# A change to a kernel

A Trainium2 kernel in raw Bass. Each change is traced through the code before it is run; then its result is given, and at the end why.

## The inputs

From the reference program:

~~~python
D_MODEL = 2048
BATCH = 1
SEQ = 512
DEPTH = 1
GRID_W = 64
CTX_LEN = 256
Q_BLOCK = 128
HEAD_DIM = 128
BRANCH_W = 512
N_BRANCHES = 4
MIX_W = N_BRANCHES * BRANCH_W
A_HEADS = 4
A_KV_HEADS = 2
B_HEADS = 4
NA_KH = 8
NA_KW = 16
C_HEADS = 4
C_KV_HEADS = 2
WINDOW = 128
D_HEADS = 4
MLA_KV_RANK = 512
MLA_NOPE = 128
MLA_ROPE = 64
MLA_V = 128
MLA_QK = MLA_NOPE + MLA_ROPE
ROPE_THETA = 10000.0
EPS = 1e-6
IN_SPLITS = (
    A_HEADS * HEAD_DIM, A_KV_HEADS * HEAD_DIM, A_KV_HEADS * HEAD_DIM, BRANCH_W,
    B_HEADS * HEAD_DIM, B_HEADS * HEAD_DIM, B_HEADS * HEAD_DIM, BRANCH_W,
    C_HEADS * HEAD_DIM, C_KV_HEADS * HEAD_DIM, C_KV_HEADS * HEAD_DIM, BRANCH_W,
    D_HEADS * MLA_QK, MLA_KV_RANK, MLA_ROPE, BRANCH_W,
)
IN_COLS = sum(IN_SPLITS)
DEPTH_2 = 2
POOL_WINDOWS = (2, 4, 8, 16)
POOL_GROUPS = len(POOL_WINDOWS)
POOL_WIDTH = D_MODEL // 2
POOL_GC = POOL_WIDTH // POOL_GROUPS
DSA_HEADS = 16
DSA_HEAD_DIM = 64
DSA_WIDTH = DSA_HEADS * DSA_HEAD_DIM
def setup_inputs(seed=0):
    out = dict(first_inputs(seed))
    for name, value in second_inputs(seed + 1).items():
        if name != "x":
            out[name + "_2"] = value
    return out
def setup_inputs(seed=0):
    import zlib
    import numpy as np
    out = dict(_drawn_inputs(seed))
    spreads = {}
    factors = {'ctx': 4.438,
     'norm_g': 8.0,
     'b_ada': 8.0,
     'a_q_g': 8.0,
     'a_k_g': 8.0,
     'b_q_g': 8.0,
     'b_k_g': 8.0,
     'b_rpb': 8.0,
     'c_q_g': 8.0,
     'c_k_g': 8.0,
     'c_sink': 8.0,
     'd_q_g': 8.0,
     'd_k_g': 8.0,
     'd_kv_g': 8.0,
     'd_w_uk': 7.342,
     'even_norm_2': 4.371,
     'even_pool_scale_2': 8.0,
     'even_q_gain_2': 8.0,
     'even_k_gain_2': 8.0,
     'odd_norm_2': 8.0,
     'odd_q_gain_2': 8.0,
     'odd_k_gain_2': 8.0,
     'odd_sinks_2': 50.979}
    for name, (base, spread) in spreads.items():
        noise = np.random.default_rng([zlib.crc32(name.encode()), seed]).standard_normal(out[name].shape)
        drawn = base * np.exp(spread * noise) if base else spread * noise
        out[name] = jnp.asarray(drawn.astype(out[name].dtype))
    for name, factor in factors.items():
        out[name] = (out[name] * factor).astype(out[name].dtype)
    return out
~~~

## The kernel

This version passes the check below. Parts that the changes do not touch are left out, as marked.

~~~python
from contextlib import ExitStack
import numpy as np
import concourse.bass as bass
from concourse import mybir
F32 = mybir.dt.float32
F32R = mybir.dt.float32r
ALU = mybir.AluOpType
ACT = mybir.ActivationFunctionType
AX = mybir.AxisListType.X
P = 128
D = 2048
KT = D // P
HALF = KT // 2
SEQ, CTX = 512, 256
TOK = SEQ + CTX
# ... lines 16 to 19 left out
HEAD = 128
NOPE, ROPE = 128, 64
# ... lines 22 to 45 left out
def shape_constants():
    t = {}
    t["ident"] = np.eye(P, dtype=np.float32)
    t["ones"] = np.ones((P, P), np.float32)
# ... lines 50 to 56 stand in the diff
    row, col = (tok // GRID_W).astype(np.float32), (tok % GRID_W).astype(np.float32)
    for name, rot in (("rope_a", HEAD), ("rope_d", ROPE)):
        n = rot // 4
        inv = (np.float32(10000.0) ** (-np.arange(n, dtype=np.float32) / np.float32(n))).astype(np.float32)
# ... lines 61 to 68 stand in the diff
    for i, n in enumerate(dist):
        n = int(max(n, 0))
        if n < NBUCKET // 2:
# ... lines 72 to 77 left out
    t["onehot"] = (np.arange(NBUCKET)[:, None] == bucket[None, :]).astype(np.float32)
    causal = np.where(dist >= 0, 0.0, NEG)
    window = np.where((dist >= 0) & (dist < P), 0.0, NEG)[NDIST - NDIST_W:]
    t["dist_mask"] = np.tile(np.concatenate([causal, window])[None], (BIAS_HEADS, 1)).astype(np.float32)
    p, j = np.arange(P)[:, None], np.arange(3 * P)[None, :]
    win = np.where(np.abs(p + P - j) <= P, 0.0, NEG)
    qc, kc = (np.arange(P) % GRID_W)[:, None], np.arange(GRID_W)[None, :]
    cs = np.clip(qc - 8, 0, GRID_W - 16)
    colm = np.where((kc >= cs) & (kc < cs + 16), 0.0, NEG)
    inv = np.stack([1.0 / np.minimum(np.arange(16) + 1, w) for w in POOL_WINDOWS])
    t["masks"] = np.concatenate([win, np.zeros((P, CTX)), colm], axis=1).astype(np.float32)
    t["tri"] = np.where(np.arange(P)[None, :] <= np.arange(P)[:, None], 0.0, NEG).astype(np.float32)
    t["inv_count"] = np.tile(inv.reshape(1, -1), (P, 1)).astype(np.float32)
    return t
class Group:
    def __init__(self, kind, n=SEQ, gain=None, rotate=False, ones="ones", per=HEAD, dst=None, j=0, width=P,
                 layer=0):
        self.kind, self.n, self.gain, self.rotate, self.ones, self.per = kind, n, gain, rotate, ones, per
# ... lines 96 to 102 stand in the diff
        self.t = self.y = self.hooks = self.rounds = self.gate_before = 0
def spans(n):
    return [(0, min(n, 512))] + ([(512, n)] if n > 512 else [])
def keys(mixer, qt):
    return TOK if mixer != "c" else CTX + P * (3 if 0 < qt < QT - 1 else 2)
class Links:
# ... lines 109 to 113 left out
    def wait(self):
        self.eng.wait_ge(self.sem, self.n)
    def link(self, ins):
# ... lines 117 to 123 stand in the diff
    def group(kind, w, col, **kw):
        G = Group(kind, **kw)
        G.js = G.j % 2
        G.split = kind not in ("kn", "vn")
        G.src = (w, col) if w else None
        if G.split:
            G.g = count["g"]
            count["g"] += 1
        if w:
            G.r, G.rs = count["r"], count["r"] % 2
            count["r"] += 1
# ... lines 135 to 139 left out
        G.c, G.cs = count["c"], count["c"] % 2
        count["c"] += 1
        G.acc_free = acc_free[G.c - 2] if G.c >= 2 else None
        if kind in ("norm", "qn", "kn", "ckv"):
            G.norm = count["norm"]
            if kind != "ckv" or G.j == 3:
                count["norm"] += 1
        if kind in ("norm", "qn", "kn", "ckv", "plain"):
            G.stage = count["stage"]
            count["stage"] += 1
# ... lines 150 to 158 stand in the diff
            G.silu = count["silu"]
            count["silu"] += 1
        if kind == "block":
            acc_free.append(("raw_out", 8))
            return G
        if kind in ("copy", "qr", "kr", "vn", "kn"):
            G.copy = count["copy"]
            count["copy"] += 1
        if kind in ("kn", "vn"):
            G.fp32 = count["fp32"]
            count["fp32"] += 1
        acc_free.append({"norm": ("xn_done", G.norm + 1),
                         "qn": ("xn_done", G.norm + 1),
                         "ckv": ("staged", G.stage + 1),
                         "plain": ("staged", G.stage + 1),
                         "silu": ("silu_done", G.silu + 1)}.get(kind, ("copied", G.copy + 1)))
        return G
    late = []
    def after(kind, w, col, j, layer=0, dst=None, gain=None, hooks=(), rounds=0):
        G = Group(kind, gain=gain, dst=dst, j=j, layer=layer)
        G.js, G.src, G.phase = j % 2, (w, col), 2
        G.t, G.g, G.r, G.c = len(late), count["g"], count["r"], count["c"]
        G.rs, G.cs = G.r % 2, G.c % 2
        for n in "grc":
            count[n] += 1
        G.raw_free, G.acc_free = raw_free[G.r - 2], acc_free[G.c - 2]
        G.dmas = 3 if kind == "ikw" else 1
        landed[G.rs] += 16 * G.dmas
        G.landed = landed[G.rs]
        raw_free.append(("lo_done", 2 * G.g + 2))
        acc_free.append(("taken", G.t + 1))
        if kind in ("norm", "kvn"):
            G.norm = turn["norm"]
            turn["norm"] += 1
        if kind == "silu":
            turn["silu"] += 1
        if kind in ("norm", "kvn", "silu", "plain", "ikw"):
            G.y = len(gated) % 2
            G.gate_before = gated[-2] if len(gated) > 1 else 0
            gated.append(turn["silu"] if kind == "silu" else 0)
        G.hooks, G.rounds = hooks, rounds
# ... lines 200 to 202 left out
    turn, gated = dict(norm=0, silu=0), []
    def run(groups, **kw):
        groups[0].fill = kw.pop("fill", None)
        order.append(("run", dict(groups=groups, **kw)))
    def stage(name, **kw):
        order.append((name, dict(kw, total=dict(count))))
    def mixer(m, c0, heads_kv, rotate):
        q, k = f"{m}_q", f"{m}_k"
        keys = [group("norm", "w_in", c0 + 512 + P * j, n=TOK, gain=k, rotate=rotate, dst="K", j=j)
# ... lines 212 to 214 left out
        queries = lambda: [group("norm", "w_in", c0 + P * j, gain=q, rotate=rotate, dst="Q", j=j) for j in range(4)]
        if m == "c":
            gs = keys + values()
            gs += queries()
            gs += [group("silu", "w_in", c0 + 512 + 2 * P * heads_kv + P * j, j=j, dst="GATE")
                   for j in range(4)]
            for s in range(8):
                gs[4 + s].gate_cols = (8 + 2 * s, 9 + 2 * s)
                gs[4 + s].gate_after = gs[3].aux + 1
# ... lines 224 to 228 left out
        if m == "a":
# ... lines 230 to 232 left out
            gs[5].fold, gs[7].fold = 0, 1
# ... lines 234 to 238 left out
    stage("start", blocks=blocks)
    for m, c0, kv, rotate in (("a", A0, 2, True), ("b", B0, 4, False), ("c", C0, 2, True)):
        run(mixer(m, c0, kv, rotate), fill=0 if m == "a" else None)
        stage("attend", mixer=m)
# ... lines 243 to 246 left out
    gs2 = [group("qn", "w_in", q0 + 192 * h, gain="d_qn", j=h, dst="Q", rotate=h % 2 == 1) for h in range(4)]
    gs3 = [group("silu", "w_in", lat + 512 + 64 + P * j, j=j, dst="GATE") for j in range(4)]
    kn, vn, both = [], [], []
    for kind in ("kn", "kn", "vn", "kn", "vn", "kn", "vn", "vn", "vn", "vn"):
        if kind == "kn":
            h = len(kn)
            kn.append(group("kn", None if h else "w_uk", 0, n=TOK, gain="d_kn", j=h, dst="KD", rotate=h % 2 == 1))
            kn[h].weights, kn[h].rope_keys = kn[0], gs4[0]
# ... lines 255 to 258 left out
        both.append((kn if kind == "kn" else vn)[-1])
    raw_free[kn[0].r] = ("fp32_done", kn[-1].fp32 + 1)
    raw_free[vn[0].r] = ("fp32_done", vn[-1].fp32 + 1)
    run(gs4 + gs5 + gs + gs2 + gs3 + both)
    stage("attend", mixer="d")
# ... lines 264 to 269 left out
    for j in range(8):
        after("silu", "even_w_in", E_PGATE + P * j, j, hooks=at4("index", 3 * j)[0:3])
# ... lines 272 to 276 left out
    for j in range(8):
        after("silu", "even_w_in", E_DGATE + P * j, 8 + j, hooks=at4("dsa", 4 * j))
# ... lines 279 to 287 left out
    for j in range(KT):
        after("silu", "odd_w_in", O_GATE + P * j, j, layer=2,
# ... lines 290 to 293 left out
    for G in late:
# ... lines 295 to 298 left out
    stage("late", groups=late)
# ... lines 300 to 312 left out
def build(nc, T, out):
# ... lines 314 to 333 left out
    def const(name, cols, area=small):
        t = at(name, cols, area[0])
        area[0] += -(-4 * cols // 32) * 32
# ... lines 337 to 343 stand in the diff
    FOLD = const("fold_sb", 2)
    CS = at("cond_silu", 32 * KT, 188 * K1)
    EPS_T = const("eps_sb", 1)
    INVC = const("inv_count_sb", 4 * 16, high)
    MX, NG, SM, RI, ES = (const(n, 8) for n in ("row_max", "neg_max", "row_sum", "row_inv", "sink_exp"))
    M8 = const("top8", 3 * 8, high)
    IW = const("index_weight", QT * 16, high)
    BIAS = const("gate_bias", 8, high)
# ... lines 352 to 354 left out
    QR = at("q_rope", 2 * SEQ, 168 * K1)
    GATE = at("gate_t", 4 * SEQ, 172 * K1)
    PB = [at(f"p{s}", TOK, (180 + 3 * s) * K1) for s in range(2)]
# ... lines 358 to 362 left out
    XN1, TMP1 = at("normed1", TOK, 199 * K1), at("rotated1", SEQ, 202 * K1)
# ... lines 364 to 366 left out
    KRR = at("k_rope_raw", TOK, 204 * K1)
    QRP = at("q_rope_padded", 4 * SEQ, 88 * K1)
    QRSQ = at("q_rope_sq", 2 * SEQ, 156 * K1)
    KR, KRSQ = at("k_rope", 2 * TOK, 0), at("k_rope_sq", TOK, 160 * K1)
# ... lines 371 to 407 left out
    DST = dict(Q=Q, K=K, V=V, GATE=GATE, KD=KD, Q2=Q2, Q3=Q3)
# ... lines 409 to 415 left out
    with ExitStack() as ctx:
        ACC = ctx.enter_context(nc.psum_tensor("acc", [P, 2, 1024], F32))
        SSQ = ctx.enter_context(nc.psum_tensor("ssq", [P, 1024], F32))
        AUX = ctx.enter_context(nc.psum_tensor("aux", [P, 1024], F32))
        S = {n: ctx.enter_context(nc.semaphore(n)) for n in (
            "loaded", "loaded2", "nbr_spread", "dist_spread", "rb_in", "rb_mm", "rb_tab", "rb_stored", "x_saved", "xi0", "xi1", "xi2", "xi3", "xi4", "xi5", "xl0", "xl1", "xl2", "xl3", "o_spilled",
            "o_loaded", "raw0", "raw1", "ada0", "ada1", "ada2", "ada3", "ga0", "ga1", "nb0", "nb1", "tb0", "tb1",
            "tb2", "tb3", "out0", "out1", "rope_in", "pw_in", "tri_in",
            "x_squared", "x_root", "x_scaled", "x_turned", "x_out_dve", "x_out_act", "x_here", "x_total", "x_std", "cond_clear", "cond_ready",
# ... lines 425 to 431 stand in the diff
            "taken", "xg_hi", "xg_lo", "sq_ready", "sum_done", "rstd_ready", "gated", "sq_made", "sq_low", "sq_summed", "std_made",
            "rs_made", "normed", "y_turned", "y_copied", "pooled", "pool_mm", "py_done", "ot_hi", "ot_lo", "sel_done",
            "fin_turned", "fin_copied",
# ... lines 435 to 437 left out
        def need(eng, name, value):
            if isinstance(value, int) and value <= 0:
                return
            eng.wait_ge(S[name], value)
# ... lines 442 to 446 left out
        def ktile(t, kt, n):
            return t[:, kt * n:(kt + 1) * n]
# ... lines 449 to 458 left out
        def behind(G, prev):
            return prev is not None and prev.kind in ("norm", "kvn") and G.kind != "silu"
# ... lines 461 to 467 left out
        for n, (name, G) in enumerate(flat):
            if G is None:
# ... lines 470 to 472 left out
        stream = [(n, G) for n, (name, G) in enumerate(flat) if G is not None]
        for (n, G), (m, H) in zip(stream, stream[1:]):
# ... lines 475 to 484 left out
        def walk(step, flush, stages):
            prev = prev2 = None
            for name, item in order:
                if name != "run":
                    if prev is not None or prev2 is not None:
# ... lines 490 to 503 left out
        def acc(G, n=None):
# ... lines 505 to 511 left out
        cos, sin = ROPE_T[:, 0:SEQ], ROPE_T[:, SEQ:2 * SEQ]
# ... lines 513 to 516 left out
        src_block = lambda G: T["w_in"][512 * G.j:512 * (G.j + 1), bass.ds(G.src[1], 512)].rearrange(
# ... lines 518 to 520 left out
        bank = lambda b, n=512: ACC[:, b // 2, 512 * (b % 2):512 * (b % 2) + n]
# ... lines 522 to 525 left out
        def settled(eng, total, names):
            key = {"xn_done": "norm", "rope_done": "rope", "silu_done": "silu", "aux_free": "aux",
                   "copied": "copy", "stage_used": "stage", "staged": "stage"}
# ... lines 529 to 532 left out
        def _(sp):
            def start(item):
                for t, name in ((COLS, "cols"), (IDENT, "ident"), (FOLD, "fold")):
# ... lines 536 to 550 left out
                ada(0, (2, 3))
                sp.dma_start(RELB[:], T["rel_bias_2"]).then_inc(S["rb_in"], 16)
                sp.dma_start(ONEH[:], T["onehot"]).then_inc(S["rb_in"], 16)
# ... lines 554 to 560 stand in the diff
                sp.dma_start(dt_d, DTAB[:]).then_inc(S["rb_stored"], 16)
                for chunk in range(2, 8):
                    ada(chunk)
# ... lines 564 to 567 left out
            def step(G, prev, prev2):
                if not G.src:
# ... lines 570 to 572 left out
                name, c = G.src
                if G.kind in ("kn", "vn"):
# ... lines 575 to 596 left out
            def late(item):
                for G in item["groups"]:
                    release(sp, G.raw_free)
                    raw, sem = RAW[G.rs], S[f"raw{G.rs}"]
                    name, c = G.src
# ... lines 602 to 618 left out
                    if G.kind == "silu" and G.hooks and G.hooks[0][1] == "dsa":
# ... lines 620 to 628 left out
                    if G.kind == "silu" and G.layer == 2:
# ... lines 630 to 635 left out
            walk(step, lambda *a: None, dict(start=start, late=late))
        @block.scalar
        def _(act):
            A = nc.scalar
            def start(item):
# ... lines 641 to 662 left out
                def ada_row(chunk):
# ... lines 664 to 666 left out
                    A.activation(ktile(AROW, b, 512), AUX[:, 512 * b:512 * b + 512], ACT.Copy).then_inc(S["ada_row"], 1)
# ... lines 668 to 706 left out
                                act.wait_ge(S["half_done"], 2 * n + 2)
                            A.activation(ktile(GRAW, j, SEQ), bank(j), ACT.Copy).then_inc(S["raw_out"], 1)
                    hi(G.next, 1)
# ... lines 710 to 716 stand in the diff
                             COLS[:, COL["cond"]:COL["cond"] + 32].rearrange("p (k b) -> p k b", b=2), ACT.Silu)\
                 .then_inc(S["cond_ready"], 1)
            def chore(G):
                if G.chore == "cond":
                    cond(1)
                elif G.chore == "silu_a":
                    act.wait_ge(S["bias_taken"], 1)
# ... lines 724 to 731 left out
                elif G.chore == "silu_b":
                    act.wait_ge(S["bias_taken"], 2)
# ... lines 734 to 742 left out
            def post(G):
                if G is None:
# ... lines 745 to 747 left out
                if k in ("norm", "qn", "kn", "plain", "ckv"):
                    need(act, "stage_used", G.stage)
                if k == "kn":
                    A.activation(SQ[:, 0:G.n], acc(G), ACT.Square).then_inc(S["staged"], 1)
                    A.activation(out_of(G), acc(G), ACT.Copy).then_inc(S["copied"], 1)
                elif k in ("norm", "qn"):
# ... lines 754 to 759 left out
                elif k == "silu":
                    if G.j == 0:
                        need(act, "o_spilled", 16 * (G.silu // 4 + 2))
                    A.activation(out_of(G), acc(G), ACT.Silu).then_inc(S["silu_done"], 1)
                elif k == "qr":
                    A.activation(ktile(QR, G.j, SEQ), acc(G), ACT.Copy)
# ... lines 766 to 771 left out
            def std(G):
                if G is None or G.kind not in ("norm", "qn", "kn", "ckv"):
# ... lines 774 to 776 left out
                RS = RS1
                per = {"qn": NOPE + ROPE, "kn": NOPE + ROPE, "ckv": RANK}.get(G.kind, G.per)
                need(act, "stage_used", G.stage + 1)
                need(act, "xn_done", G.norm)
                A.activation(RS[:, 0:G.n], SSQ[:, 0:G.n], ACT.Sqrt, bias=EPS_T[:], scale=1.0 / per)\
                 .then_inc(S["std_done"], 1)
            def step(G, prev, prev2):
# ... lines 784 to 786 left out
                if prev is not None and prev.gate_cols and prev.gate_cols[1] % 4 == 3:
# ... lines 788 to 792 left out
                    A.activation(GROW[:, 512 * r:512 * r + 512], AUX[:, 512:1024], ACT.Copy).then_inc(S["gate_row"], 1)
# ... lines 794 to 796 left out
                if G.next is not None:
# ... lines 798 to 800 left out
            def flush(prev, prev2):
                post(prev)
                if prev is not None and prev.gate_cols:
                    act.wait_ge(S["gate_mm"], 8 + KT)
                    A.activation(GROW[:, 3 * 512:], AUX[:, 512:1024], ACT.Copy).then_inc(S["gate_row"], 1)
                std(prev)
            def attend(item):
# ... lines 808 to 818 left out
                def exp(n):
# ... lines 820 to 824 left out
                    src = ACC[:, u % 2, 0:nk] if m in "ad" else PB[u % 2][:, 0:nk]
                    e = A.activation(PB[u % 2][:, 0:nk], src, ACT.Exp, bias=NG[:, c:c + 1],
# ... lines 827 to 841 left out
                if m == "b":
                    act.wait_ge(S["nbr_spread"], 16)
                    settled(act, item["total"], ("xn_done", "rope_done", "stage_used", "aux_free"))
                    nbr(0)
                    nbr(1)
                if m == "d":
                    settled(act, item["total"], ("xn_done", "half_done"))
# ... lines 849 to 877 left out
                if m == "c":
                    act.dma_start(ROPE_T[:], T["rope_d"]).then_inc(S["rope_in"], 16)
            def index(s):
                j, qt = IDX_UNITS[s]
                nk = P * (qt + 1)
                bank = (AUX, SSQ)[s % 2][:].rearrange("p (h n) -> p h n", n=512)[:, :, 0:nk]
# ... lines 884 to 928 left out
            def late(item):
                unit = dict(index=index, dsa=dsa, swa=swa)
                def after(G):
                    if G is None:
                        return
                    if G.kind in ("norm", "kvn"):
                        SQ, RS = scratch(G)
# ... lines 936 to 1003 left out
        def _(pool):
# ... lines 1005 to 1018 left out
            def side(G):
                if G is None:
                    return
                if G.kind == "norm" and G.rotate:
# ... lines 1023 to 1025 left out
                    G_.tensor_tensor(out_of(G)[:, 0:SEQ], XN1[:, 0:SEQ], cos, ALU.mult).then_inc(S["cos_done"], 1)
            def step(G, prev, prev2):
                if G.split:
# ... lines 1029 to 1032 left out
                    if G.next is not None:
                        lo(G.next, 0)
                side(prev)
                if G.kind == "kn" and G.j == 0:
# ... lines 1037 to 1085 left out
            def late(item):
                unit = dict(index=lambda s: None, dsa=dsa, swa=swa)
                for G in item["groups"]:
# ... lines 1089 to 1091 left out
                    if G.next is not None:
# ... lines 1093 to 1095 left out
                    if G.next is not None:
# ... lines 1097 to 1113 left out
            walk(step, lambda prev, prev2: side(prev), dict(start=start, attend=attend, late=late))
        @block.vector
        def _(dve):
            Vv = nc.vector
            L = Links(dve, S["dve_link"])
            def start(item):
                dve.wait_ge(S["loaded"], 16 * 3)
                for name, d in (("a_q", HEAD), ("b_q", HEAD), ("c_q", HEAD), ("d_qn", 192), ("d_qr", 192),
# ... lines 1122 to 1203 left out
                                dve.wait_ge(S["half_done"], 2 * n + 2)
                            Vv.tensor_copy(ktile(GATE, j, SEQ), bank(j)).then_inc(S["raw_out"], 1)
                full(3)
# ... lines 1207 to 1213 stand in the diff
                if G.kind == "plain":
                    need(dve, "stage_used", G.stage + 1)
                    nt = G.n // P
                    dst = VA if G.width == 256 else V
                    Vv.tensor_copy(tiles(dst, nt, G.width)[:, :, G.j * P:(G.j + 1) * P], tiles(AUX, nt))\
                      .then_inc(S["aux_free"], 1)
            def norm(G):
                if G is None:
                    return
                k = G.kind
                if k not in ("norm", "qn", "kn", "ckv") or (k == "ckv" and G.j < 3):
                    return
                XN, RS = XN1, RS1[:, 0:G.n]
                need(dve, "std_done", G.norm + 1)
                Vv.reciprocal(RS, RS).then_inc(S["rs_done"], 1)
                need(dve, "rs_done", G.norm + 1)
                if k == "norm" and G.rotate:
# ... lines 1231 to 1236 stand in the diff
                elif k in ("qn", "kn"):
                    Vv.scalar_tensor_tensor(out=out_of(G), in0=acc(G) if k == "qn" else out_of(G), scalar=gain(G),
                                            in1=RS, op0=ALU.mult, op1=ALU.mult)
                    rows = slice(64 * (G.j % 2), 64 * (G.j % 2) + 64)
                    if k == "qn":
                        src = dst = ktile(QR, G.j // 2, SEQ)[rows]
                        g = COLS[rows, COL["d_qr"]:COL["d_qr"] + 1]
                    else:
                        src, dst = KRR[rows, :], ktile(KR, G.j // 2, TOK)[rows]
                        g = COLS[rows, COL["d_kr"]:COL["d_kr"] + 1]
                    Vv.scalar_tensor_tensor(out=dst, in0=src, scalar=g, in1=RS[rows, :], op0=ALU.mult,
                                            op1=ALU.mult).then_inc(S["xn_done"], 1)
                else:
# ... lines 1250 to 1253 left out
                    e.then_inc(S["xn_done"], 1)
            def pad_queries():
                dve.wait_ge(S["pad_clear"], 1)
                for h in range(4):
                    rows = slice(64 * (h % 2), 64 * (h % 2) + 64)
                    Vv.tensor_copy(ktile(QRP, h, SEQ)[rows, :], ktile(QR, h // 2, SEQ)[rows, :])\
                      .then_inc(S["pad_done"], 1)
            def rotate(G):
# ... lines 1262 to 1272 stand in the diff
                    dst = ktile(QR, G.j // 2, SEQ) if G.kind == "qn" else ktile(KR, G.j // 2, TOK)[:, 0:SEQ]
                    L.link(Vv.tensor_tensor(dst, dst, cos, ALU.mult))
                Vv.tensor_tensor(dst, dst, TMP, ALU.add).then_inc(S["rope_done"], 1)
                need(dve, "rope_done", G.rope + 1)
            def take_bias(r):
                dve.wait_ge(S["bias_turned"], r + 1)
                Vv.tensor_copy(BIAS[:, 4 * r:4 * r + 4].unsqueeze(2),
                               SSQ[:, 1000 + 8 * r:1008 + 8 * r].rearrange("p (j b) -> p j b", b=2)[:, :, 0:1])\
                  .then_inc(S["bias_taken"], 1)
            def step(G, prev, prev2):
                rotate(prev2)
                side(prev)
                norm(prev)
                if G.kind == "kn" and G.j == 1:
                    pad_queries()
                if prev is not None and prev.fold is not None:
                    take_bias(prev.fold)
            step.eng = dve
            def flush(prev, prev2):
                rotate(prev2)
                side(prev)
                norm(prev)
                rotate(prev)
                if prev is not None and prev.fold is not None:
                    take_bias(prev.fold)
# ... lines 1298 to 1300 left out
            def attend(item):
                m = item["mixer"]
                U0 = FIRST_U[m]
                settled(dve, item["total"], ("silu_done",))
                if m in "ab":
                    dve.wait_ge(S["gate_silu"], 4 if m == "a" else 8)
                if m == "c":
                    dve.wait_ge(S["gate_turned"], 1)
                    n = 2 * KT
                    Vv.tensor_tensor(ADA[:, 4 * KT:6 * KT].rearrange("p (g b) -> p g b", b=2),
                                     AUX[:, 640:640 + n].rearrange("p (g b) -> p g b", b=2),
# ... lines 1312 to 1336 left out
                def finish(n):
# ... lines 1338 to 1341 left out
                    Vv.tensor_tensor(o, AUX[:, 512:512 + P], g, ALU.mult).then_inc(S["out_done"], 1)
# ... lines 1343 to 1347 left out
                for n in range(16):
# ... lines 1349 to 1362 left out
                    Vv.tensor_scalar(ON[u % 2][:], AUX[:, 0:P], RI[:, c:c + 1], None, ALU.mult)\
# ... lines 1364 to 1415 left out
            def dsa(s):
# ... lines 1417 to 1420 left out
                if s >= 4:
# ... lines 1422 to 1426 left out
                    Vv.tensor_tensor(o, AUX[:, (u % 2) * 512:(u % 2) * 512 + P], o, ALU.mult).then_inc(S["d_fin"], 1)
# ... lines 1428 to 1447 left out
            def swa(s):
# ... lines 1449 to 1452 left out
                if s >= 3:
# ... lines 1454 to 1458 left out
                    Vv.tensor_tensor(o, AUX[:, (u % 2) * 512:(u % 2) * 512 + 256], o, ALU.mult).then_inc(S["w_fin"], 1)
# ... lines 1460 to 1487 left out
            def late(item):
# ... lines 1489 to 1526 left out
                def after(G):
# ... lines 1528 to 1541 left out
                    elif k == "ikw":
                        dve.wait_ge(S["y_turned"], 1)
                        L.done(Vv.tensor_copy(IDR[:], IDENT[:]))
                        L.done(Vv.tensor_copy(ONESR[:], ONES64[:]))
                        Vv.tensor_scalar(IW[:], AUX[:, 0:64], 1.0 / 32, None, ALU.mult).then_inc(S["y_copied"], 1)
# ... lines 1547 to 1549 left out
                    elif k == "plain":
                        dve.wait_ge(S["y_turned"], 3 + G.j)
                        Vv.tensor_copy(tiles(V3, QT, 256)[:, :, G.j * P:(G.j + 1) * P], tiles(AUX, QT))\
                          .then_inc(S["y_copied"], 1)
                    elif k == "final":
                        dve.wait_ge(S["fin_turned"], G.j + 1)
                        need(dve, f"out{G.js}", 16 * (G.j // 2))
                        Vv.tensor_copy(FOUT[G.js][:], AUX[:, 512 * G.js:512 * G.js + 512]).then_inc(S["fin_copied"], 1)
                    elif k in ("norm", "kvn"):
                        SQ, RS = scratch(G)
                        y = Y[G.y]
                        if k == "kvn":
                            dve.wait_ge(S["y_turned"], 2)
                            Vv.tensor_copy(V2[:], AUX[:, 0:QT * 64]).then_inc(S["y_copied"], 1)
# ... lines 1564 to 1582 left out
                def pool_group(G):
# ... lines 1584 to 1586 left out
                    src = a
                    for step_ in range(w + 1):
                        dst = PS[step_ % 2]
                        L.done(Vv.tensor_copy(dst[:, 0:n], src[:, 0:n]))
                        L.link(Vv.tensor_tensor(dst[:, n:SEQ], src[:, n:SEQ], src[:, 0:SEQ - n], ALU.add))
                        src, n = dst, 2 * n
                    pl = PL[G.j % 4]
                    need(dve, "pool_mm", (G.j - 2) // 2)
                    L.link(Vv.tensor_tensor(src[:, 0:16], src[:, 0:16], INVC[:, 16 * w:16 * w + 16], ALU.mult))
                    Vv.tensor_tensor(pl[:, 0:16], src[:, 0:16], a[:, 0:16], ALU.subtract)
                    Vv.scalar_tensor_tensor(out=pl[:, 16:SEQ], in0=src[:, 16:SEQ], scalar=1.0 / POOL_WINDOWS[w],
                                            in1=a[:, 16:SEQ], op0=ALU.mult, op1=ALU.subtract).then_inc(S["pooled"], 1)
                def pool_out(G):
                    if G is None or G.kind != "pin" or G.j % 2 == 0:
# ... lines 1601 to 1603 left out
                    for b in range(2):
                        j = G.j - 1 + b
                        o = ktile(OT, j, SEQ)
                        Vv.scalar_tensor_tensor(out=o, in0=AUX[:, b * 512:(b + 1) * 512],
# ... lines 1608 to 1610 left out
                for G in item["groups"]:
# ... lines 1612 to 1616 left out
                    if G.kind == "silu" and G.layer == 0 and G.j >= 8:
# ... lines 1618 to 1634 left out
            walk(step, flush, dict(start=start, attend=attend, late=late))
        @block.tensor
        def _(pe):
# ... lines 1638 to 1648 left out
            def start(item):
                pe.wait_ge(S["loaded"], 16 * 3)
                pe.wait_ge(S["cond_ready"], 1)
                def piece(chunk, s):
# ... lines 1653 to 1656 left out
                    ada_piece(AUX[:, 512 * b:512 * b + 512], ktile(ADAR, s, KT * P), s).then_inc(S["ada_mm"], 1)
                def fold(chunk):
# ... lines 1659 to 1688 left out
                fold(0)
# ... lines 1690 to 1696 left out
                for n, G in enumerate(item["blocks"]):
                    for half in range(2):
                        pe.wait_ge(S["lo_done"], 2 * G.g + half + 1)
                        pe.wait_ge(S["hs_lo"], 4 * G.j + 2 * half + 2)
                        for j in range(4):
# ... lines 1702 to 1715 left out
                            if n < 7 and half == 1 and j == 1:
                                fold(n + 1)
                        if half == 0:
                            e.then_inc(S["half_done"], 1)
            def first(G):
                if G is None:
                    return
                SQ, k = SQ1, G.kind
                if k in ("norm", "qn", "kn", "ckv"):
                    need(pe, "staged", G.stage + 1)
                    if k != "ckv" or G.j == 0:
                        need(pe, "std_done", G.norm)
                    if k == "kn":
                        need(pe, "copied", G.rope_keys.copy + 1)
                    for a, b in spans(G.n):
                        more = k in ("qn", "kn")
                        e = mm(SSQ[:, a:b], ONES[:], SQ[:, a:b], k != "ckv" or G.j == 0,
                               (G.j == 3) if k == "ckv" else not more)
                        if more:
                            rows = slice(64 * (G.j % 2), 64 * (G.j % 2) + 64)
                            sq = ktile(QRSQ, G.j // 2, SEQ) if k == "qn" else KRSQ
                            e = mm(SSQ[:, a:b], ONES[rows, :], sq[rows, a:b], False, True)
                    e.then_inc(S["stage_used"], 1)
                elif k == "plain":
                    need(pe, "staged", G.stage + 1)
                    need(pe, "aux_free", G.aux)
                    if G.first_use:
                        pe.wait_ge(S["gate_row"], 2)
                    for t in range(G.n // P):
                        e = turn(AUX[:, t * P:(t + 1) * P], SQ[:, t * P:(t + 1) * P])
                    e.then_inc(S["stage_used"], 1)
# ... lines 1747 to 1757 stand in the diff
                release(pe, G.acc_free)
                if G.kind == "kn":
# ... lines 1760 to 1775 left out
                else:
                    hh, hl, n = H1H, H1L, TOK
                    for half in range(2):
                        need(pe, "lo_done", 2 * G.g + half + 1)
                        for k8 in range(HALF):
                            k = half * HALF + k8
                            if G.fill is not None:
# ... lines 1783 to 1793 left out
                for g in G.gate_cols:
# ... lines 1795 to 1799 left out
                    if g == 8:
                        pe.wait_ge(S["cond_ready"], 2)
                        need(pe, "aux_free", G.gate_after)
                    pe.wait_ge(S[f"ga{g % 2}"], 16 * (g // 2 + 1))
                    ada_piece(AUX[:, 512:1024], GADA[g % 2], g % 4).then_inc(S["gate_mm"], 1)
                if G.fold is not None:
                    pe.wait_ge(S["gate_row"], G.fold + 1)
                    for j in range(4):
                        e = mm(SSQ[:, 1000 + 8 * G.fold + 2 * j:1002 + 8 * G.fold + 2 * j],
                               GROW[:, 512 * G.fold + j * P:512 * G.fold + (j + 1) * P], FOLD[:], True, True)
                    e.then_inc(S["bias_turned"], 1)
            step.eng = pe
            def flush(prev, prev2):
                first(prev)
                second(prev)
            def attend(item):
                m = item["mixer"]
                U0 = FIRST_U[m]
                settled(pe, item["total"], ("xn_done", "rope_done", "silu_done", "aux_free", "copied"))
                if m == "c":
                    pe.wait_ge(S["gate_row"], 6)
                    for g in range(KT):
                        e = mm(AUX[:, 640 + 2 * g:642 + 2 * g], GROW[:, g * P:(g + 1) * P], FOLD[:], True, True)
                    e.then_inc(S["gate_turned"], 1)
# ... lines 1824 to 1847 left out
                def out_turn(n):
# ... lines 1849 to 1851 left out
                    turn(AUX[:, 512:512 + P], ON[u % 2][:]).then_inc(S["turned"], 1)
                scores(0)
                scores(1)
                for n in range(16):
# ... lines 1856 to 1870 left out
                    for b in range(nb):
                        tile = lat0 + b if b < nb - 2 else QT + b - (nb - 2)
                        e = mm(AUX[:, 0:P], PTS[u % 2][:, b * P:(b + 1) * P],
# ... lines 1874 to 1878 left out
            def index(s):
# ... lines 1880 to 1886 left out
                for half in range(2):
                    rows = slice(64 * half, 64 * half + 64)
                    mm((AUX, SSQ)[s % 2][:, 512 * half:512 * half + nk], IQ[rows, j * SEQ + qt * P:j * SEQ + (qt + 1) * P],
                       IK[rows, 0:nk], True, True).then_inc(S["i_scored"], 1)
            def dsa(s):
                if s >= 4:
# ... lines 1893 to 1897 left out
                    for b in range(qt + 1):
                        for half in range(2):
                            e = mm(AUX[64 * half:64 * half + 64, (u % 2) * 512:(u % 2) * 512 + P], V2[:, b * 64:b * 64 + 64],
# ... lines 1901 to 1930 left out
            def swa(s):
                if s >= 3:
# ... lines 1933 to 1939 left out
                    for tl in range(2):
                        t, at_ = 2 * tp + tl, (u % 2) * 512 + tl * P
                        for kb in (0, 1) if t else (1,):
                            for half in range(2):
                                e = mm(AUX[64 * half:64 * half + 64, at_:at_ + P],
# ... lines 1945 to 1973 left out
            def late(item):
                unit = dict(index=index, dsa=dsa, swa=swa)
                def first(G):
# ... lines 1977 to 1983 left out
                    if k == "kvn":
                        pe.wait_ge(S["py_done"], 8)
                        for t in range(QT):
                            e = turn(AUX[:, t * 64:(t + 1) * 64], Y[G.y][64:128, t * P:(t + 1) * P], slice(64, 128))
                        e.then_inc(S["y_turned"], 1)
                    if k == "ikw":
                        pe.wait_ge(S["taken"], G.t + 1)
                        for t in range(QT):
                            e = turn(AUX[:, t * 16:(t + 1) * 16], Y[G.y][64:80, t * P:(t + 1) * P], slice(64, 80))
                        e.then_inc(S["y_turned"], 1)
                    if k == "plain":
                        pe.wait_ge(S["taken"], G.t + 1)
                        need(pe, "y_copied", 2 + G.j)
                        for t in range(QT):
                            e = turn(AUX[:, t * P:(t + 1) * P], Y[G.y][:, t * P:(t + 1) * P])
                        e.then_inc(S["y_turned"], 1)
                    if k == "wout" and G.j == KT - 1:
                        pe.wait_ge(S["sum_done"], KT * (G.layer + 1))
                        mm(SSQ[:, 0:SEQ], ONES[:], SUMN[:], True, True).then_inc(S["x_total"], 1)
# ... lines 2003 to 2104 left out
~~~

## The check

Each version is built for the chip and then run in the instruction-level simulator with its race detector on. The run must end, and the outputs must be finite and agree with the reference within bounds. A version can fail by a data race, a semaphore race, a deadlock, NaN or inf, wrong values, a read of memory that it has not written, or a refusal by the build. The simulator fills memory that was never written with NaN and refuses most reads of bytes that still belong to an earlier tile. The race detector takes semaphore waits and drains, with what follows from them, as order. Queue order serves between TensorE's matmuls and transposes, except in the row-tile case below; on another engine it does not order a compute instruction's write after an earlier compute instruction's read, whatever the distance. It also counts as data races, when nothing orders them, two engines on one PSUM bank and 32-partition quadrant, reads included; two matmuls from different row tiles of one tiling mode into one bank and quadrant; and two Pool instructions in which different Q7 cores both read or both write the same 16 partitions, the cores being counted from each operand's start partition. A wait on an engine's compute instruction covers its earlier compute instructions. Most reads of SBUF or PSUM bytes last written under another tensor's name are refused, padding included.

## Change 1, to the kernel above

~~~diff
--- before.py
+++ after.py
@@ -50,7 +50,7 @@
     t["fold"] = (np.arange(P)[:, None] % 32 == np.arange(2)[None, :]).astype(np.float32)
     half = np.arange(P) // 64
     t["ones64"] = (half[:, None] == half[None, :]).astype(np.float32)
-    for name, rot in (("swap_a", HEAD), ("swap_d", ROPE)):
+    for name, rot in (("swap_d", ROPE),):
         partner = (np.arange(P) // rot) * rot + (np.arange(P) % rot + rot // 2) % rot
         t[name] = (np.arange(P)[:, None] == partner[None, :]).astype(np.float32)
     tok = np.arange(SEQ)
@@ -61,8 +61,9 @@
         ang = np.concatenate([row[:, None] * inv, col[:, None] * inv], axis=-1).astype(np.float32).T
         cos, sin = np.cos(ang).astype(np.float32), np.sin(ang).astype(np.float32)
         reps = P // rot
+        signed = [sin, -sin] if rot == HEAD else [-sin, sin]
         t[name] = np.concatenate([np.tile(np.concatenate([cos, cos]), (reps, 1)),
-                                  np.tile(np.concatenate([-sin, sin]), (reps, 1))], axis=1)
+                                  np.tile(np.concatenate(signed), (reps, 1))], axis=1)
     m = np.arange(NDIST)
     dist = SEQ - 1 - m
     bucket = np.zeros(NDIST, np.int64)
@@ -96,7 +97,7 @@
         self.dst, self.j, self.width, self.layer = dst, j, width, layer
         self.gate_cols, self.gate_after, self.fill, self.weights = (), 0, None, None
         self.src, self.dmas, self.raw_free, self.landed, self.rs, self.cs, self.split = None, 0, None, 0, 0, 0, True
-        self.g = self.r = self.c = self.norm = self.stage = self.aux = self.rope = self.silu = 0
+        self.perm = self.g = self.r = self.c = self.norm = self.stage = self.aux = self.rope = self.silu = 0
         self.copy = self.resid = self.fp32 = 0
         self.fold, self.chore, self.first_use = None, None, False
         self.phase, self.next, self.primed, self.whole = 1, None, False, False
@@ -117,7 +118,7 @@
         self.done(ins)
         self.wait()
 def plan():
-    count = dict(g=0, r=0, c=0, norm=0, stage=0, aux=0, rope=0, silu=0, copy=0, fp32=0)
+    count = dict(g=0, r=0, c=0, norm=0, stage=0, aux=0, rope=0, silu=0, copy=0, fp32=0, perm=0)
     landed = [0, 0]
     raw_free, acc_free = [], []
     order = []
@@ -150,9 +151,11 @@
         if kind == "plain":
             G.aux = count["aux"]
             count["aux"] += 1
+        if G.rotate and kind != "norm":
+            G.aux, G.perm = count["aux"], count["perm"]
+            count["aux"] += 1
+            count["perm"] += 1
         if G.rotate:
-            G.aux = count["aux"]
-            count["aux"] += 1
             G.rope = count["rope"]
             count["rope"] += 1
         if kind == "silu":
@@ -337,7 +340,7 @@
         assert small[0] <= 136 * K1
         return t
     IDENT, ONES, ONES64 = const("ident_sb", P), const("ones_sb", P), const("ones64_sb", P)
-    SWAP_A, SWAP_D = const("swap_a_sb", P), const("swap_d_sb", P)
+    SWAP_D = const("swap_d_sb", P)
     ROPE_T = const("rope_sb", 2 * SEQ)
     COLS = const("cols_sb", NCOL)
     ADA = const("ada_sb", ADA_CALLS * 2)
@@ -425,7 +428,7 @@
             "ada_mm", "ada_row", "ada_turned", "ada_cols", "gate_mm", "gate_row", "gate_turned", "gate_taken",
             "bias_turned", "bias_taken", "gate_acc", "raw_out", "gb_saved", "gb_in", "gate_silu", "shift_cols",
             "scales", "hs_hi", "hs_lo", "h_sum", "hf_hi", "h_full", "hc_ready", "hc_hi", "hc_lo", "half_done", "hi_done", "lo_done", "staged", "stage_used",
-            "std_done", "rs_done", "xn_done", "perm_done", "cos_done", "aux_free", "rope_done", "silu_done",
+            "std_done", "rs_done", "xn_done", "perm_done", "partner_done", "cos_done", "aux_free", "rope_done", "silu_done",
             "copied", "fp32_done", "pad_clear", "pad_done", "dve_link", "pool_link",
             "s_ready", "neg_ready", "p_ready", "t_ready", "pt_ready", "o_ready", "on_ready", "turned", "out_done",
             "bias_ready", "o_hi", "o_lo", "od_hi", "od_lo",
@@ -554,7 +557,7 @@
                 sp.dma_start(DMASK[:], T["dist_mask"]).then_inc(S["rb_in"], 16)
                 ada(1)
                 weights(blocks[1])
-                for t, name in ((ONES, "ones"), (ONES64, "ones64"), (SWAP_A, "swap_a"), (SWAP_D, "swap_d"),
+                for t, name in ((ONES, "ones"), (ONES64, "ones64"), (SWAP_D, "swap_d"),
                                 (ROPE_T, "rope_a"), (INVC, "inv_count"), (MASKS, "masks")):
                     sp.dma_start(t[:], T[name]).then_inc(S["loaded2"], 16)
                 sp.wait_ge(S["rb_tab"], 2)
@@ -710,7 +713,7 @@
                 full_hi(3)
                 act.wait_ge(S["raw_out"], 8)
                 act.dma_start(gb_d.rearrange("k p t -> p k t"), tiles(GRAW, 4, SEQ)).then_inc(S["gb_saved"], 16)
-                act.wait_ge(S["loaded2"], 16 * 7)
+                act.wait_ge(S["loaded2"], 16 * 6)
             def cond(n):
                 need(act, "cond_clear", n)
                 A.activation(CS[:].rearrange("p (k c) -> p k c", c=32)[:, :, 0:2],
@@ -1207,7 +1210,7 @@
                 dve.wait_ge(S["ada_mm"], 32)
                 Vv.tensor_copy(CS[:].rearrange("p (k c) -> p k c", c=32)[:, :, 0:2],
                                ADA[:, 0:2 * KT].rearrange("p (k b) -> p k b", b=2)).then_inc(S["shift_cols"], 1)
-                dve.wait_ge(S["loaded2"], 16 * 7)
+                dve.wait_ge(S["loaded2"], 16 * 6)
             def side(G):
                 if G is None:
                     return
@@ -1231,6 +1234,10 @@
                     need(dve, "rope_done", G.rope)
                     Vv.scalar_tensor_tensor(out=XN[:, 0:G.n], in0=acc(G), scalar=gain(G), in1=RS, op0=ALU.mult,
                                             op1=ALU.mult).then_inc(S["xn_done"], 1)
+                    need(dve, "xn_done", G.norm + 1)
+                    for a, b in ((0, 64), (64, 0)):
+                        Vv.tensor_tensor(TMP1[a:a + 64, :], XN[b:b + 64, 0:SEQ], sin[b:b + 64, :], ALU.mult)\
+                          .then_inc(S["partner_done"], 1)
                 elif k == "norm":
                     Vv.scalar_tensor_tensor(out=out_of(G), in0=acc(G), scalar=gain(G), in1=RS, op0=ALU.mult,
                                             op1=ALU.mult).then_inc(S["xn_done"], 1)
@@ -1262,11 +1269,13 @@
                 if G is None or not G.rotate:
                     return
                 TMP = TMP1[:]
-                need(dve, "rope_in", 16 if G.kind in ("qn", "kn") else 0)
-                need(dve, "perm_done", G.rope + 1)
-                Vv.tensor_tensor(TMP, AUX[:, 0:SEQ], sin, ALU.mult).then_inc(S["aux_free"], 1)
-                need(dve, "aux_free", G.aux + 1)
+                if G.kind != "norm":
+                    need(dve, "rope_in", 16)
+                    need(dve, "perm_done", G.perm + 1)
+                    Vv.tensor_tensor(TMP, AUX[:, 0:SEQ], sin, ALU.mult).then_inc(S["aux_free"], 1)
+                    need(dve, "aux_free", G.aux + 1)
                 if G.kind == "norm":
+                    need(dve, "partner_done", 2 * G.rope + 2)
                     dst = out_of(G)[:, 0:SEQ]
                     need(dve, "cos_done", G.rope + 1)
                 else:
@@ -1282,11 +1291,11 @@
             def step(G, prev, prev2):
                 rotate(prev2)
                 side(prev)
+                if prev is not None and prev.fold is not None:
+                    take_bias(prev.fold)
                 norm(prev)
                 if G.kind == "kn" and G.j == 1:
                     pad_queries()
-                if prev is not None and prev.fold is not None:
-                    take_bias(prev.fold)
             step.eng = dve
             def flush(prev, prev2):
                 rotate(prev2)
@@ -1723,6 +1732,8 @@
                 SQ, k = SQ1, G.kind
                 if k in ("norm", "qn", "kn", "ckv"):
                     need(pe, "staged", G.stage + 1)
+                    if G.fold in (0, 1):
+                        pe.wait_ge(S["bias_taken"], G.fold + 1)
                     if k != "ckv" or G.j == 0:
                         need(pe, "std_done", G.norm)
                     if k == "kn":
@@ -1747,11 +1758,10 @@
             def second(G):
                 if G is None:
                     return
-                if G.rotate:
+                if G.rotate and G.kind != "norm":
                     need(pe, "xn_done", G.norm + 1)
                     need(pe, "aux_free", G.aux)
-                    src, swap = {"norm": lambda: (XN1[:, 0:SEQ], SWAP_A),
-                                 "qn": lambda: (ktile(QR, G.j // 2, SEQ), SWAP_D),
+                    src, swap = {"qn": lambda: (ktile(QR, G.j // 2, SEQ), SWAP_D),
                                  "kn": lambda: (ktile(KR, G.j // 2, TOK)[:, 0:SEQ], SWAP_D)}[G.kind]()
                     mm(AUX[:, 0:SEQ], swap[:], src, True, True).then_inc(S["perm_done"], 1)
             def step(G, prev, prev2):
@@ -1815,6 +1825,8 @@
             def attend(item):
                 m = item["mixer"]
                 U0 = FIRST_U[m]
+                if m == "a":
+                    pe.wait_ge(S["bias_taken"], 2)
                 settled(pe, item["total"], ("xn_done", "rope_done", "silu_done", "aux_free", "copied"))
                 if m == "c":
                     pe.wait_ge(S["gate_row"], 6)
~~~

### Trace

1. Hunks in order.
- `swap_a` is no longer built. The `rope_a` sine half becomes `[sin, -sin]`, and `rope_d` keeps `[-sin, sin]`.
- `Group.perm` and the counter `perm` are new. A rotated "norm" group loses its `aux` number and keeps `rope`.
- `SWAP_A` and its DMA go, and the two `loaded2` waits fall to 16*6.
- Semaphore `partner_done` is new.
- DVE `norm` writes `TMP1` by two 64-partition products across the halves. `rotate` skips AUX for "norm".
- DVE `step` puts `take_bias` before `norm`. `flush` is not touched.
- PE `first` waits on `bias_taken` for a folded norm group, `second` skips "norm", and attend "a" waits for `bias_taken` 2.

2. `loaded2`. The list is now ONES, ONES64, SWAP_D, ROPE_T, INVC, MASKS: six DMAs of 16, total 96 = 16*6. The ACT and DVE waits agree. Any wait in an omitted line cannot be checked.

3. Sign and halves. The old form was `TMP[i] = XN[(i+64)%128] * table[i]`, with table -sin for i<64 and +sin above. The new pair (a=0, b=64) gives `TMP1[0:64] = XN[64:128]*sin[64:128]`, and that half of the table is now -sin. The pair (64, 0) uses rows 0:64, now +sin. The cos/sin angle repeats every 64 rows because `np.concatenate([cos, cos])` has halves of 64 and reps is 1. The values agree. The "qn"/"kn" groups read `rope_d`, whose signs are unchanged and which arrives behind `rope_in`.

4. Operand legality. Both SBUF inputs start at partition b and the output at a, each 0 or 64, with 64 rows. The Trainium skill's VectorE page warns of two SBUF inputs starting in different quadrants; here they start in the same one. An output in another quadrant than the last output's only makes an instruction held.

5. Does the partner product read `XN1` before it lands? `need(dve, "xn_done", G.norm + 1)` stands between, on the incrementing instruction itself. ROPE_T was waited for in `start`.

6. `TMP1` reuse. Keys 0 and 1 of mixer a have rope 0 and 1. DVE runs norm(g0), later rotate(g0) in the step whose prev is g1, and then norm(g1). rotate(g0) ends in `rope_done` and a wait for 1, and norm(g1) also has `need(dve, "rope_done", G.rope)` = 1. So the add has finished reading `TMP1` before it is rewritten. At c's first key rope is 6 and the wait is 6. In `flush`, rotate(prev2) precedes norm(prev), then rotate(prev).

7. `partner_done`. Each rotated norm adds 2 from DVE only. Rope 0 waits 2, rope 5 waits 12, rope 11 waits 24. Mixers a and c have six each, b none, and d's rotated groups are numbered later. The add also needs `cos_done`, so `XN1`'s DVE and Pool readers are both finished before `rope_done`. The next XN1 write waits for that.

8. Counters. Printed consumers of `aux` are plain groups, `qn`/`kn` rotation and `gate_after = gs[3].aux + 1`. In c, `gs[4 + s]` with s to 7 gives 12 groups: two keys, two values, four queries, four silu. gs[3] is a plain value and still has an aux. `aux_free` increments come in group order, since rotate(prev2) precedes side(prev). `settled` uses the same reduced totals. `perm` runs from 0 in `second` and in `rotate` alike.

9. AUX without the old permutation waits. In c the first PE write to AUX is now the transpose of gs[2] in `first`. Could DVE still be reading AUX from b's attention? `aux_free` alone is already satisfied. However, PE's step for gs[2] executes `release(pe, G.acc_free)`, which is `("xn_done", gs[0].norm + 1)`. That increment is later on DVE than all of attend b, and a wait covers earlier instructions of the engine. Ordered. In a the first plain group lies later still and has the same kind of release.

10. The bias columns. The fold matmul writes SSQ[1000:1016), in SSQ's second bank; `take_bias` reads there. Fold 0's read against fold 1's write: PE `first(gs[5])` now waits `bias_taken` 1, if gs[5] is a norm group, before step gs[7]. Fold 1's read against later SSQ use is covered by `pe.wait_ge(S["bias_taken"], 2)` at attend a. The query sums use columns 0:512, the other bank.

11. Cycle question for fold 0. PE step(gs[5]) ends with `bias_turned` 1. In the next step `first(gs[5])` waits `bias_taken` 1. DVE, with prev = gs[5], does rotate(gs[4]), side, `take_bias(0)`, then norm. None of those before the take needs the sum of gs[5]: rotate(gs[4]) needs its own partner and cos. No cycle.

12. Cycle question for fold 1. If gs[7] is last and a norm, DVE `flush` would run norm(gs[7]) waiting `std_done`, PE `first` would wait `bias_taken` 2, and that take comes after norm: a deadlock. So the kind of gs[7] decides. The a-branch's ordering lines are left out. Keys are created eagerly, while values and queries are deferred. A first-use plain group waits `gate_row` 2 in `first`, while the fold at gs[5] asks only for row 1 and the one at gs[7] for row 2. With values at gs[2] and gs[3], `first(gs[2])` would need both rows by PE step 3. At two columns per group, as c is laid out, the last two columns would come at the end of that same step at the earliest, and the kernel above would hang. Values after the queries fit all these lines: gs[5] the last query, gs[7] a plain value. Then `first(gs[7])` takes the plain branch, which has no `bias_taken` wait, DVE `flush` has no norm to do and reaches `take_bias(1)`, and attend a's wait is met. This stays an inference.

13. Remaining places. The DMA of `rope_d` over ROPE_T is issued on ACT in attend c. The new sine reads precede `rope_done` of c's groups and hence DVE's attention work, on which ACT's attention depends. `TMP1` spans 202 to 204 KiB, directly below `KRR`, size unchanged. It is now written right after `XN1`, behind `std_done`, which follows ACT and PE past the preceding attention. The semaphore list grows by one name.

14. Weighing. The one serious candidate is the deadlock at the flush of mixer a, certain if gs[7] is a norm and absent if it is a plain value; the printed waits favour the latter. The riskiest new access is the earlier write of `TMP1`, closed by `need(dve, "rope_done", G.rope)`. The forecast is a pass, with deadlock as the alternative.

Verdict before the run: it passes the check (chance of passing: 80 in 100).

### Result

The version passed the check. It also gave the right result on a Trainium2 chip.

## Why change 1 passed

A near version failed with a data race:

~~~text
PsumBankConflict: PSUM bank conflict (core 0): PE WRITE(ssq) and the earlier DVE READ(ssq) both use PSUM bank 5, partitions 0-31, and nothing orders them: the earlier instruction is DVE instruction #149 and engine PE is only synchronized with DVE instructions through #146.
Prior Instruction I-5417 : DVE TensorCopy wait:S[bias_turned]>=1 out=[dt.float32@gate_bias_84_set:[[8, 128], [1, 4]]] in=[dt.float32@ssq_set+1000:[[1024, 128], [2, 4]]]  update:S[bias_taken]++1
[cut]
~~~

From that version to this one:

~~~diff
--- before.py
+++ after.py
@@ -1292,9 +1292,9 @@
                 rotate(prev2)
                 side(prev)
+                if prev is not None and prev.fold is not None:
+                    take_bias(prev.fold)
                 norm(prev)
                 if G.kind == "kn" and G.j == 1:
                     pad_queries()
-                if prev is not None and prev.fold is not None:
-                    take_bias(prev.fold)
             step.eng = dve
             def flush(prev, prev2):
@@ -1733,4 +1733,6 @@
                 if k in ("norm", "qn", "kn", "ckv"):
                     need(pe, "staged", G.stage + 1)
+                    if G.fold in (0, 1):
+                        pe.wait_ge(S["bias_taken"], G.fold + 1)
                     if k != "ckv" or G.j == 0:
                         need(pe, "std_done", G.norm)
@@ -1824,4 +1826,6 @@
                 m = item["mixer"]
                 U0 = FIRST_U[m]
+                if m == "a":
+                    pe.wait_ge(S["bias_taken"], 2)
                 settled(pe, item["total"], ("xn_done", "rope_done", "silu_done", "aux_free", "copied"))
                 if m == "c":
~~~

The change removes PE's wait on DVE for the rotated "norm" groups. `second` no longer touches AUX for them, and they lose their `aux` number. The weak place is the gate bias in SSQ[1000:1016), which PE writes and `take_bias` reads.

In the near version DVE issued `norm(prev)` before `take_bias`. For gs[5] that is the reciprocal, the product that raises `xn_done`, two partner products, then the copy. The message fits exactly: the copy is #149 and PE is ordered only through #146, the `xn_done` product. PE's likely write is fold 1's matmul in gs[7]'s step, released by gs[5]'s `xn_done`. The message does not name that instruction. The deciding rule comes from the check's text and the message: a bank and quadrant shared by two engines needs a wait, and a wait covers only earlier instructions. The PSUM page gives the same hazard on trn2.

Now `take_bias(prev.fold)` precedes `norm(prev)`, so `xn_done` covers the read, and PE also waits for `bias_taken`. `pe.wait_ge(S["bias_taken"], 2)` guards fold 1's read before attention. Either guard alone was not run. In the old kernel, likely a plain group's `need(pe, "aux_free", G.aux)` counted gs[5]'s rotation, which DVE issues after `take_bias(0)`.

The trace in hindsight. The forecast was right. Step 10 decided it: it found fold 0's read against fold 1's write and closed it with the `bias_taken` waits. It did not note that the reordering also puts the read ahead of `xn_done`, the point the near message marks. Step 12 rested on the left-out order of mixer a and on c's two columns per group. The pass settles its doubt: with gs[7] last and a norm, `flush` would have hung, so the hang it feared is absent. Step 9's remark on mixer a and step 10's condition "if gs[5] is a norm group" also leaned on that order; #146 to #149 fit gs[5] as a rotated norm.

To carry over. When a change drops a PE wait on DVE, look for other reads of a shared PSUM bank that the wait had covered, and check whether each stands before or after the instruction whose semaphore PE still waits on.
